# A change to a kernel

A Trainium2 kernel in raw Bass. Each change is traced through the code before it is run; then its result is given, and at the end why.

## The inputs

From the reference program:

~~~python
D_MODEL = 1024
BATCH = 1
SEQ = 512
DEPTH = 2
HEAD_DIM = 64
A_HEADS = 8
A_KV_HEADS = 2
A_GROUP = A_HEADS // A_KV_HEADS
A_WINDOW = 128
A_BLOCK = 128
A_BAND_BLOCKS = 3
B_HEADS = 8
GRID_W = 64
B_MAX_ROWS = 8
B_WIN_C = 16
B_QBLOCK_C = 16
B_KBAND_C = 32
FFN_HIDDEN = -(-8 * D_MODEL // (3 * 256)) * 256
ROPE_THETA = 10000.0
EPS = 1e-6
NEG = -1e30
A_Q_W = A_HEADS * HEAD_DIM
A_KV_W = A_KV_HEADS * HEAD_DIM
B_W = B_HEADS * HEAD_DIM
IN_WIDTHS = [A_Q_W, A_KV_W, A_KV_W, B_W, B_W, B_W, D_MODEL, D_MODEL]
IN_COLS = sum(IN_WIDTHS)
IN_SPLITS = np.cumsum(IN_WIDTHS)[:-1].tolist()
RET_HEADS = 4
RET_HEAD_DIM = 128
RET_WIDTH = RET_HEADS * RET_HEAD_DIM
RET_CHUNK = 128
ROPE_BASE = 10000.0
HGRN_HEADS = 4
HGRN_HEAD_DIM = 128
HGRN_WIDTH = HGRN_HEADS * HGRN_HEAD_DIM
HGRN_CHUNK = 32
CONV_WIDTH = 512
CONV_KERNEL = 31
N_BRANCH = 3
D_FF = 2816
FFN_CONV_KERNEL = 3
ALPHA = (2.0 * DEPTH) ** 0.25
BETA = (8.0 * DEPTH) ** -0.25
LN_EPS = 1e-5
D_IN = sum(IN_SEGMENTS)
def setup_inputs(seed=0):
    out = dict(first_inputs(seed))
    for name, value in second_inputs(seed + 1).items():
        if name != "x":
            out[name + "_2"] = value
    return out
def setup_inputs(seed=0):
    import zlib
    import numpy as np
    out = dict(_drawn_inputs(seed))
    spreads = {}
    factors = {'attn_norm_g': 2.806,
     'q_norm_a': 8.0,
     'k_norm_a': 8.0,
     'sink_a': 8.0,
     'q_norm_b': 6.513,
     'k_norm_b': 6.383,
     'conv_ln_g_2': 2.845,
     'conv_ln_b_2': 2.936}
    for name, (base, spread) in spreads.items():
        noise = np.random.default_rng([zlib.crc32(name.encode()), seed]).standard_normal(out[name].shape)
        drawn = base * np.exp(spread * noise) if base else spread * noise
        out[name] = __import__('jax').numpy.asarray(drawn.astype(out[name].dtype))
    for name, factor in factors.items():
        out[name] = (out[name] * factor).astype(out[name].dtype)
    return out
~~~

## The kernel

This version passes the check below. Parts that the changes do not touch are left out, as marked.

~~~python
# ... lines 1 to 3 stand in the diff
P = 128
SEQ = 512
TT = SEQ // P
D = 1024
DC = D // P
DEPTH = 2
PANEL = 2048
RAW_SLOTS = 3
HI_SLOTS = 2
EPS1 = 1e-6
EPS2 = 1e-5
NEG = -1e30
ALPHA = (2.0 * DEPTH) ** 0.25
FFN_CHUNKS = 22
FFN_PARTS = ((0, 8), (8, 8), (16, 6))
A_HEADS = 8
REL_ROW, REL_ROWS, REL_PAD = 31, 15, 16
# ... lines 21 to 37 left out
V2, NV2 = offsets(VEC2)
# ... lines 39 to 45 left out
    def mark(self, eng, *names):
        self.count[eng] += 1
        for name in names:
            assert name not in self.found, name
            self.found[name] = (eng, self.count[eng])
        return self.sems[eng], 1
    def after(self, *name):
        if self.known is None:
            return self.sems["pe"], 1
        eng, count = self.known[name]
        return self.sems[eng], count
class Ring:
    def __init__(self, n, first=0):
        self.n, self.first, self.i, self.owner, self.slot, self.prev = n, first, 0, {}, {}, {}
    def take(self, name):
        s = self.first + self.i % self.n
        self.i += 1
        assert name not in self.slot, name
        self.slot[name], self.prev[name] = s, self.owner.get(s)
        self.owner[s] = name
class Schedule:
    def __init__(self):
        self.items, self.loads, self.splits = [], [], 0
        self.wide, self.small, self.long = Ring(3, 0), Ring(4, 3), Ring(1, 7)
# ... lines 70 to 73 left out
    def add(self, *item):
        self.items.append(item)
# ... lines 76 to 87 left out
    def bias(self, l, h):
        self.loads.append(("bias", (l, h), 0, None))
    def ada_rows(self, l, j):
# ... lines 91 to 97 stand in the diff
        self.last_use[n] = cols[-1][1]
        if k_outer:
# ... lines 100 to 108 stand in the diff
        for i, (cc, job) in enumerate(cols):
            for k0 in range(0, nk, size):
                def piece(i=i, cc=cc, job=job, k0=k0):
# ... lines 112 to 121 left out
    def temp(self, ring, n, name):
        self.tmp.setdefault(ring, Ring(n)).take(name)
    def bank(self, job):
        return next(r.slot[job] for r in (self.wide, self.small, self.long) if job in r.slot)
# ... lines 126 to 138 left out
def rms_chunk(s, l, w, c):
    s.add("h", l, w, c)
    rms_sum(s, l, w, c)
# ... lines 142 to 144 left out
def schedule_one():
# ... lines 146 to 165 left out
    for l in range(DEPTH):
# ... lines 167 to 209 left out
        def gap(pieces=1):
# ... lines 211 to 295 left out
                bias_pair(g + 1)
# ... lines 297 to 303 stand in the diff
    return s
# ... lines 305 to 324 left out
def mixer_panels():
# ... lines 326 to 333 left out
    ahead = ret[0] + ret[1] + conv(0) + ret[2] + conv(1) + ret[3] + conv(2) + hgrn[0] + conv(3) + hgrn[1]
# ... lines 335 to 357 stand in the diff
            s.product(n, 8, 256, [(i, ("fg", l, c)) for i, c in enumerate(cs)], ("H", l, "ffn"), k_outer=(u0 + j == 0))
            n += 1
            if root and u0 + j == 0:
                root()
            between()
            for c in cs:
                s.temp("fs", 2, ("fs", l, c))
                s.temp("fa", 2, ("fa", l, c))
                s.temp("silu", 4, ("silu", l, c))
                s.add("evfg", l, c)
            if root:
                for c in cs:
                    s.add("gated", l, c)
            s.product(n, 8, 256, [(i, ("fu", l, c)) for i, c in enumerate(cs)], ("H", l, "ffn"))
            n += 1
            between()
            for c in cs:
# ... lines 375 to 396 stand in the diff
    ahead, behind = mixer_panels()
    narrow = {i: NARROW_WORDS for i in range(PANELS2 - 4, PANELS2)}
    narrow.update({i: PROJ_WORDS for i, p in enumerate(ahead + behind) if p[0] == "yp"})
# ... lines 400 to 405 stand in the diff
                s.temp("hf", 2, ("hf", l, "mix", k))
                s.add("h", l, "mix", k)
# ... lines 408 to 471 left out
        for i, (kind, a, b) in enumerate(ahead + behind):
# ... lines 473 to 492 left out
            else:
                cols, rhs, nk, then = [(j, ("yp", l, a, b + j)) for j in range(2)], ("Y", l, MIX_FROM[a]), 4, mixed
            if i == 0:
                s.product(n, nk, 256, cols, rhs, k_outer=True)
                for _, job in cols:
                    then(job)
            else:
                for piece in s.lazy_product(n, nk, 256, cols, rhs, then):
                    piece()
# ... lines 502 to 530 stand in the diff
    def __init__(self, nc, tag, at, end):
        self.nc, self.tag, self.at, self.end = nc, tag, at, end
    def put(self, name, shape, dtype=F32, size=4):
        words = int(np.prod(shape[1:]))
        t = self.nc.alloc_sbuf_tensor_at(f"{name}_{self.tag}", shape, dtype, offset=self.at)
        self.at += (words * size + 31) // 32 * 32
        assert self.at <= self.end, (name, self.at, self.end)
        return t
# ... lines 539 to 543 left out
    def again(self, start, end):
        return Map(self.nc, self.tag, start, end)
# ... lines 546 to 558 left out
class Common:
    def __init__(self, nc, tag, s, steps, keep, mem, landed):
        self.nc, self.tag, self.s, self.steps, self.keep, self.landed = nc, tag, s, steps, keep, landed
# ... lines 562 to 564 left out
        self.wlo = [over.put(f"wlo{i}", [P, PANEL], R32) for i in range(RAW_SLOTS)]
        self.whi = [mem.put(f"whi{i}", [P, PANEL], R32) for i in range(HI_SLOTS)]
        self.Hhi = mem.put("Hhi", [P, DC, SEQ], R32)
        self.Hlo = mem.put("Hlo", [P, DC, SEQ], R32)
    def reuse(self, eng, name):
        prev = self.s.before(name)
        if prev is not None:
            eng.wait_ge(*self.steps.after("free", prev))
    def load_panels(self, sp, weights, load_bias=None, load_cond=None, load_ada=None, load_x=None, load_masks=None):
        for kind, src, words, n in self.s.loads:
# ... lines 575 to 589 left out
    def split_hi(self, act, n, words):
# ... lines 591 to 593 left out
        self.nc.scalar.activation(self.whi[n % HI_SLOTS][:, 0:words], self.raw[n % RAW_SLOTS][:, 0:words],
                                  ACT.Copy).then_inc(*self.steps.mark("act", ("whi", n)))
    def split_lo(self, dve, n, words):
        dve.wait_ge(*self.steps.after("whi", n))
        self.nc.vector.tensor_tensor(self.wlo[n % RAW_SLOTS][:, 0:words], self.raw[n % RAW_SLOTS][:, 0:words],
                                     self.whi[n % HI_SLOTS][:, 0:words].bitcast(F32),
                                     ALU.subtract).then_inc(*self.steps.mark("dve", ("wlo", n)))
    def products(self, pe, seen, n, width, pieces, nk, rhs):
        whi = self.whi[n % HI_SLOTS][:, 0:PANEL].rearrange("p (k n) -> p k n", n=width)
        wlo = self.wlo[n % RAW_SLOTS][:, 0:PANEL].rearrange("p (k n) -> p k n", n=width)
        if ("w", n) not in seen:
# ... lines 605 to 633 stand in the diff
        return self.s.tmp[ring].slot[name]
    def root(self, act, dve, job, rs, scale, eps):
        nc, steps = self.nc, self.steps
        tile = self.rs[self.slot("rs", rs)][:]
        if act is not None:
            self.reuse(act, rs)
            act.wait_ge(*steps.after(*job))
            nc.scalar.activation(tile, self.out_of(job)[:], ACT.Sqrt, bias=self.keep.eps[eps][:, 0:1],
                                 scale=scale).then_inc(*steps.mark("act", ("root",) + rs, ("free", job)))
        if dve is not None:
            dve.wait_ge(*steps.after("root", *rs))
            nc.vector.reciprocal(tile, tile).then_inc(*steps.mark("dve", ("recip",) + rs))
        return tile
def gate_stage(k, act, l, br, c):
    s, steps = k.s, k.steps
    job, sg = ("gate", l, br, c), ("sg", l, br, c)
# ... lines 650 to 654 left out
    nc, steps = k.nc, k.steps
    job, sg, ym, mt = ("yp", l, br, c), ("sg", l, br, c), ("ym", l, c), ("mt", l, br, c)
# ... lines 657 to 660 left out
        dst, name = (y, ym) if br == 0 else (k.mt[k.slot("mt", mt)][:], mt)
# ... lines 662 to 675 left out
    nc, steps = k.nc, k.steps
# ... lines 677 to 683 left out
def build_tables(nc, dve, act, steps, name, pos_i, inv, tmp, cos, sin, known_pos):
# ... lines 685 to 696 left out
        for f, (turn, dst) in enumerate(((0.25, cos), (0.0, sin))):
# ... lines 698 to 721 left out
    if act is not None:
        for f, dst in enumerate((cos, sin)):
            act.wait_ge(*steps.after(name, f, 7))
            nc.scalar.activation(dst, rs[f % len(rs)], ACT.Sin).then_inc(*steps.mark("act", (name, f)))
class Keep:
    def __init__(self, nc, mem):
        self.X = mem.put("X", [P, DC, SEQ])
        self.mod = mem.put("mod", [P, DEPTH, 48])
# ... lines 730 to 744 stand in the diff
    with ExitStack() as ctx:
# ... lines 746 to 748 left out
        steps = Steps(sems, known)
# ... lines 750 to 755 left out
        mem = io["mem"]("b1")
        keep = io["keep"]
        k = Common(nc, "b1", s, steps, keep, mem, landed)
        k.bank = [ctx.enter_context(t) for t in psum_banks(nc, "b1")]
        bd64 = mem.put("bd64", [P, P])
        rot64 = mem.put("rot64", [P, P])
        vec = mem.put("vec", [P, DEPTH, NV1])
# ... lines 763 to 766 left out
        ulow = mem.at
        k.Uhi, k.Ulo = mem.put("Uhi", [P, DC, SEQ], R32), mem.put("Ulo", [P, DC, SEQ], R32)
        area = mem.at
        QA, KD, VA = mem.put("QA", [P, 4, SEQ]), mem.put("KD", [P, 2, SEQ]), mem.put("VA", [P, TT, P])
# ... lines 771 to 774 left out
        QB, KB, VB = mem.put("QB", [P, 4, SEQ]), mem.put("KB", [P, 4, SEQ]), mem.put("VB", [P, TT, 4 * P])
# ... lines 776 to 781 left out
        qa, RX, EQ = mem.put("qa", [P, SEQ]), mem.put("RX", [P, SEQ]), mem.put("EQ", [P, SEQ])
        k.rs = [qa, mem.put("rs", [P, SEQ])]
# ... lines 784 to 788 left out
        vf, k.sq = shared("vf", ulow + 3 * upper, 2), shared("sq", ulow + 3 * upper + upper // 2, 2)
        t1, t2 = shared("t1", sc_at, 2), shared("t2", sc_at + upper // 2, 1)[0]
        k.ym = shared("ym", area, 7) + [ym7]
        mm = mem.again(area_b, bm_at)
        k.Mhi, k.Mlo = mm.put("Mhi", [P, DC, SEQ], R32), mm.put("Mlo", [P, DC, SEQ], R32)
# ... lines 794 to 801 left out
        after, mark, slot, reuse = steps.after, steps.mark, k.slot, k.reuse
        X = keep.X
# ... lines 804 to 808 left out
        def vcol(l, name, c=0):
            j = V1[name] + c
            return vec[:, l, j:j + 1]
# ... lines 812 to 861 left out
                        nc.gpsimd.tensor_tensor(qa[:], qa[:], k.sq[slot("sq", ("sq", l, w, c))][:], ALU.add)\
# ... lines 863 to 892 left out
        def _(act):
# ... lines 894 to 900 left out
            for kind, *a in s.items:
# ... lines 902 to 909 left out
                elif kind == "ssq":
# ... lines 911 to 918 left out
                    nc.scalar.activation(dst, X[:, c], ACT.Square).then_inc(*mark("act", ("sq", l, w, c)))
                elif kind == "rstd":
                    l, w = a
                    act.wait_ge(*after("ss", l, w))
# ... lines 923 to 926 left out
                    nc.scalar.activation(RX[:], k.out_of(("ss", l, w))[:], ACT.Sqrt, bias=keep.eps[EPS1][:, 0:1],
                                         scale=1.0 / D).then_inc(*mark("act", ("norm", l, w), ("free", ("ss", l, w))))
                elif kind == "h":
                    l, w, c = a
                    if l > 0 or w == "ffn":
                        act.wait_ge(*after("x", l, w, c))
                    elif c % (DC // X_PARTS) == 0:
# ... lines 934 to 940 stand in the diff
                        continue
# ... lines 942 to 1011 left out
        def _(dve):
            dve.wait_ge(gain_landed, 16)
            for kind, *a in s.items:
# ... lines 1015 to 1023 left out
                elif kind == "rstd":
                    l, w = a
                    if w == "attn":
                        dve.wait_ge(*after("ss", l, w))
                        nc.vector.tensor_scalar(EQ[:], k.out_of(("ss", l, w))[:], EPS1 / D, EPS1 * EPS1, ALU.mult,
                                                ALU.add).then_inc(*mark("dve", ("eq", l)))
                    dve.wait_ge(*after("norm", l, w))
# ... lines 1031 to 1037 stand in the diff
                        .then_inc(*mark("dve", ("h", l, w, c)))
                elif kind == "evz":
# ... lines 1040 to 1066 left out
                    nc.vector.scalar_tensor_tensor(out=rs, in0=k.out_of(("ss", l, c))[:], scalar=1.0 / 64, in1=EQ[:],
                                                   op0=ALU.mult, op1=ALU.add)\
# ... lines 1069 to 1240 left out
                    nc.tensor.matmul(k.out_of(("ss", l, w))[:], keep.ones[:], qa[:], start=True, stop=True)\
# ... lines 1242 to 1246 left out
                    nc.tensor.matmul(k.out_of(("ss", l, c))[:], bd64[:], k.sq[slot("sq", ("sq", l, c))][:],
                                     start=True, stop=True).then_inc(*mark("pe", ("ss", l, c), ("free", ("sq", l, c))))
# ... lines 1249 to 1317 left out
def block_two(nc, io, known):
    from contextlib import ExitStack
    s = schedule_two()
    with ExitStack() as ctx:
# ... lines 1322 to 1324 left out
        steps = Steps(sems, known)
        landed = [sem(f"panel_landed{i}") for i in range(RAW_SLOTS)]
        const_landed, table_landed, out_landed = sem("const_landed"), sem("table_landed"), sem("out_landed")
        mem, keep, d, end = io["mem"]("b2"), io["keep"], io["dram"], io["end"]
        k = Common(nc, "b2", s, steps, keep, mem, landed)
        k.bank = [ctx.enter_context(t) for t in psum_banks(nc, "b2")]
# ... lines 1331 to 1336 stand in the diff
        ulo_at = mem.at
        k.Ulo = mem.put("Ulo", [P, 12, SEQ], R32)
        cos, sin = mem.put("cos", [P, SEQ]), mem.put("sin", [P, SEQ])
        area = mem.at
# ... lines 1341 to 1347 left out
        RQ, RK, VV, GG = ([mem.put(f"{n}{i}", [P, SEQ]) for i in range(2)] for n in ("RQ", "RK", "VV", "GG"))
# ... lines 1349 to 1353 left out
        k.sq = [mem.put(f"sq{i}", [P, SEQ]) for i in range(2)]
        k.rs = [mem.put(f"rs{i}", [P, SEQ]) for i in range(2)]
# ... lines 1356 to 1361 left out
        TL = mem.again(um.at - SEQ * 4, um.at).put("TL", [P, SEQ])
        hf = [mem.again(ulow + i * SEQ * 4, ulow + (i + 1) * SEQ * 4).put(f"hf{i}", [P, SEQ]) for i in range(2)]
# ... lines 1364 to 1369 stand in the diff
        fs, fa = ([ff.put(f"{n}{i}", [P, SEQ]) for i in range(2)] for n in ("fs", "fa"))
        silu = [ff.put(f"silu{i}", [P, SEQ]) for i in range(4)]
        fw, fv = ([ff.put(f"{n}{i}", [P, SEQ]) for i in range(2)] for n in ("fw", "fv"))
        tab = mem.again(past_tables, end)
        tab_tmp = [tab.put(f"tab{i}", [P, SEQ]) for i in range(3)]
        invt = tab.put("inv", [P, 1])
        after, mark, slot, reuse = steps.after, steps.mark, k.slot, k.reuse
        X, nv, act_e, ng, nt = keep.X, nc.vector, nc.scalar, nc.gpsimd, nc.tensor
# ... lines 1378 to 1380 left out
        def buf(name):
            return ring[name[0]][slot(name[0], name)][:]
        def vcol(l, name, c=0):
            j = V2[name] + c
# ... lines 1385 to 1390 stand in the diff
            return ap.rearrange("p (b two l) -> p b two l", two=2, l=L)
# ... lines 1392 to 1401 left out
        def _(sp):
# ... lines 1403 to 1405 left out
            for dst, src in loads:
                sp.dma_start(dst, src).then_inc(const_landed, 16)
            k.load_panels(sp, d["w2"])
            for c in range(DC):
                sp.wait_ge(*after("xn", DEPTH - 1, "ffn", c))
                sp.dma_start(d["out"][:, c], X[:, c]).then_inc(out_landed, 16)
            sp.wait_ge(out_landed, 16 * DC)
        @block.gpsimd
        def _(pool):
            for kind, *a in s.items:
# ... lines 1416 to 1425 stand in the diff
                                ("hf", l, w, c))
# ... lines 1427 to 1451 left out
        def _(act):
# ... lines 1453 to 1457 left out
            for kind, *a in s.items:
# ... lines 1459 to 1523 left out
                elif kind == "evmix":
                    if a[1:] == [2, 0]:
# ... lines 1526 to 1539 stand in the diff
                    act.wait_ge(*after(*job))
                    reuse(act, dst)
                    act_e.activation(buf(dst), k.out_of(job)[:], ACT.Identity, bias=vcol(l, "fconv_b", ch),
                                     scale=vcol(l, "fconv_w", 3 * ch + 2)).then_inc(*mark("act", dst))
                    if kind == "evfg":
                        act.wait_ge(*after("ft", l, "fa", c, 0))
                        reuse(act, ("fs", l, c))
                        act_e.activation(buf(("fs", l, c)), buf(dst), ACT.Sigmoid).then_inc(*mark("act", ("fs", l, c)))
# ... lines 1548 to 1552 left out
        def _(dve):
            dve.wait_ge(const_landed, 16 * NCONST2)
            nv.memset(lb[:, 0], 0.0).then_inc(*mark("dve", ("lb0",)))
            nv.memset(oml[:, 0], 1.0).then_inc(*mark("dve", ("oml0",)))
            j0, j1 = V2["lb0"], V2["lb1"]
            nv.tensor_tensor(lb[:, 1], vec[:, 0, j1:j1 + 4], vec[:, 0, j0:j0 + 4], ALU.subtract)\
# ... lines 1559 to 1564 stand in the diff
                if kind == "split":
# ... lines 1566 to 1578 stand in the diff
                    z, job, sg = k.out_of(("z", l, t, i))[:], ("z", l, t, i), ("st", l, t, i)
# ... lines 1580 to 1631 left out
                    nv.tensor_tensor(acc[:, c], acc[:, c], buf(("rs", l)), ALU.mult).then_inc(*mark("dve", *names))
# ... lines 1633 to 1743 left out
                elif kind == "evout" or kind == "evdown":
                    l, c = a[0], a[-1]
                    w, part = ("mix", 0) if kind == "evout" else ("ffn", a[1])
# ... lines 1747 to 1782 stand in the diff
                    y, z = buf(dst), k.out_of(job)
                    dve.wait_ge(*after(*dst))
                    for tap in (1, 0):
# ... lines 1786 to 1789 left out
                        dve.wait_ge(*after("ft", l, dst[0], c, tap))
                    if kind == "evfg":
                        reuse(dve, ("silu", l, c))
                        dve.wait_ge(*after("fs", l, c))
                        nv.tensor_tensor(buf(("silu", l, c)), y, buf(("fs", l, c)), ALU.mult)\
                            .then_inc(*mark("dve", ("silu", l, c), ("free", ("fs", l, c)), ("free", dst)))
# ... lines 1796 to 1801 left out
        def _(pe):
            pe.wait_ge(const_landed, 16 * NCONST2)
            seen = set()
            for kind, *a in s.items:
# ... lines 1806 to 1876 left out
                elif kind == "hpv":
# ... lines 1878 to 1887 left out
                    mm.then_inc(*mark("pe", job, ("free", ("at", l, b, h)), ("free", ("VV", l, b, h))))
                elif kind == "cmean":
                    l = a[0]
                    reuse(pe, job)
                    for c in range(4):
                        pe.wait_ge(*after("cv", l, c, CONV_K - 1))
                        mm = nt.matmul(k.out_of(job)[:], keep.ones[:], acc[:, c], start=(c == 0), stop=(c == 3))
                    mm.then_inc(*mark("pe", job))
                elif kind == "css":
                    l = a[0]
                    reuse(pe, job)
                    for c in range(4):
                        sq = ("sq", l, "c", c)
                        pe.wait_ge(*after(*sq))
# ... lines 1902 to 1918 stand in the diff
    ones = np.ones((P, P), np.float32)
    bd64 = np.kron(np.eye(2), np.ones((64, 64))).astype(np.float32)
    def rotation(half):
# ... lines 1922 to 1949 left out
    nk, width = (rows[1] - rows[0]) // P, P * len(cols)
    part = w[rows[0]:rows[1]].reshape(nk, P, -1, P)[:, :, list(cols)]
# ... lines 1952 to 1979 left out
        for kind, u, v in sum(mixer_panels(), []):
# ... lines 1981 to 2003 left out
    pad = np.zeros(REL_PAD, np.float32)
# ... lines 2005 to 2019 left out
    keep = Keep(nc, low)
# ... lines 2021 to 2036 left out
~~~

## The check

Each version is built for the chip and then run in the instruction-level simulator with its race detector on. The run must end, and the outputs must be finite and agree with the reference within bounds. A version can fail by a data race, a semaphore race, a deadlock, NaN or inf, wrong values, a read of memory that it has not written, or a refusal by the build. The simulator fills memory that was never written with NaN and refuses most reads of bytes that still belong to an earlier tile.

## Change 1, to the kernel above

~~~diff
--- before.py
+++ after.py
@@ -1,3 +1,4 @@
+import itertools
 import numpy as np
 import concourse.bass as bass
 from concourse import mybir
@@ -91,7 +92,7 @@
         if j == 0:
             self.loads.append(("cond", l, 0, None))
         self.loads.append(("ada", (l, j), 0, None))
-    def product(self, n, nk, width, cols, rhs, k_outer=False):
+    def product(self, n, nk, width, cols, rhs, k_outer=False, midway=None):
         self.begin(n)
         for _, job in cols:
             self.wide.take(job)
@@ -100,9 +101,12 @@
             steps = [(k, cc, job) for k in range(nk) for cc, job in cols]
         else:
             steps = [(k, cc, job) for cc, job in cols for k in range(nk)]
-        half = len(steps) // 4
-        self.add("mm", n, width, steps[:half], nk, rhs)
+        quarter, half = len(steps) // 4, len(steps) // 2
+        self.add("mm", n, width, steps[:quarter], nk, rhs)
         self.split_ahead(n + 1)
+        self.add("mm", n, width, steps[quarter:half], nk, rhs)
+        if midway:
+            midway()
         self.add("mm", n, width, steps[half:], nk, rhs)
     def lazy_product(self, n, nk, width, cols, rhs, then=None, size=4):
         self.last_use[n] = cols[-1][1]
@@ -297,7 +301,7 @@
         gap(len(todo))
         n = mix_pieces(s, todo, n, l, 1)
         gap(len(todo))
-        n = out_stages(s, n, l, lambda c: rms_chunk(s, l, "ffn", c), ada_panel, at_once=True)
+        n = out_stages(s, n, l, lambda c: rms_chunk(s, l, "ffn", c), ada_panel)
         n = ffn_stages(s, n, l, (lambda c: rms_chunk(s, l + 1, "attn", c)) if l + 1 < DEPTH else None, ada_panel,
                        root=lambda: rms_root(s, l, "ffn"))
         assert ada_done
@@ -335,23 +339,17 @@
     ahead += hgrn[2] + mixed(0, 0, (0,)) + hgrn[3] + mixed(0, 0, (1,)) + mixed(1, 0)
     return ahead, mixed(2, 0) + mixed(0, 1) + mixed(1, 1) + mixed(2, 1)
 MIX_FROM = (0, 8, 4)
-def out_stages(s, n, l, summed, between=lambda: None, at_once=False):
+def out_stages(s, n, l, column, between=lambda: None, halfway=None):
     for p in range(4):
-        s.product(n, 8, 256, [(j, ("out", l, 2 * p + j)) for j in range(2)], ("M", l), k_outer=(p == 0))
+        s.product(n, 8, 256, [(j, ("out", l, 2 * p + j)) for j in range(2)], ("M", l), k_outer=(p == 0),
+                  midway=halfway if p == 2 else None)
         n += 1
         between()
         for c in (2 * p, 2 * p + 1):
             s.add("evout", l, c)
-            if at_once:
-                summed(c)
-        for c in (2 * p - 2, 2 * p - 1):
-            if c >= 0 and not at_once:
-                summed(c)
-    if not at_once:
-        summed(6)
-        summed(7)
+            column(c)
     return n
-def ffn_stages(s, n, l, summed, between=lambda: None, root=None):
+def ffn_stages(s, n, l, column, between=lambda: None, root=None, halfway=None):
     for part, (u0, nu) in enumerate(FFN_PARTS):
         for j in range(nu // 2):
             cs = [u0 + 2 * j, u0 + 2 * j + 1]
@@ -375,22 +373,16 @@
                 s.temp("fw", 2, ("fw", l, c))
                 s.temp("fv", 2, ("fv", l, c))
                 s.add("evfu", l, part, c)
-        last = part == len(FFN_PARTS) - 1 and summed
+        last = part == len(FFN_PARTS) - 1
         for p in range(4):
             s.product(n, nu, 256, [(j, ("down", l, part, 2 * p + j)) for j in range(2)], ("U", l, part),
-                      k_outer=(p == 0))
+                      k_outer=(p == 0), midway=halfway if last and p == 2 else None)
             n += 1
             between()
             for c in (2 * p, 2 * p + 1):
                 s.add("evdown", l, part, c)
-                if last and root:
-                    summed(c)
-            for c in (2 * p - 2, 2 * p - 1):
-                if last and c >= 0 and not root:
-                    summed(c)
-        if last and not root:
-            summed(6)
-            summed(7)
+                if last and column:
+                    column(c)
     return n
 def schedule_two():
     s = Schedule()
@@ -400,6 +392,7 @@
     plan_panels(s, PANELS2, narrow)
     n = 0
     for l in range(DEPTH):
+        s.add("pad", l)
         if l == 0:
             s.add("tables", 0)
             for k in range(DC):
@@ -502,29 +495,37 @@
                     if i < len(ahead):
                         gap()
             n += 1
-        n = out_stages(s, n, l, lambda c: mean_sum(s, l, "mix", c))
+        n = out_stages(s, n, l, lambda c: ln_column(s, l, "mix", c), halfway=lambda: ln_half(s, l, "mix"))
         if l + 1 < DEPTH:
             s.add("tables", l + 1)
         layer_norm_stages(s, l, "mix", (l, "ffn"))
-        n = ffn_stages(s, n, l, lambda c: mean_sum(s, l, "ffn", c))
+        n = ffn_stages(s, n, l, lambda c: ln_column(s, l, "ffn", c), halfway=lambda: ln_half(s, l, "ffn"))
         layer_norm_stages(s, l, "ffn", (l + 1, "mix") if l + 1 < DEPTH else None)
     return s
-def mean_sum(s, l, w, c):
-    if c == 0:
-        s.small.take(("mn", l, w))
-    s.add("lnsum", l, w, c)
+def ln_half(s, l, w):
+    s.small.take(("mh", l, w))
+    s.add("lnhalf", l, w)
+SQUARED = (0, 1, 4, 2, 3, 5, 6)
+def ln_column(s, l, w, c):
+    for i in {4: (0, 1), 5: (2, 3)}.get(c, ()):
+        s.add("lnc", l, w, i)
+    for i in {4: (0, 1, 4), 5: (2, 3, 5), 6: (6,), 7: (7,)}.get(c, ()):
+        if i > 0:
+            s.temp("sq", 2, ("sq", l, w, i))
+        s.add("lnsq", l, w, i)
 def layer_norm_stages(s, l, w, after):
+    s.small.take(("mn", l, w))
     s.small.take(("ss", l, w))
+    s.temp("rs", 2, ("rs", l, w))
+    s.add("lnend", l, w)
     for k in range(DC):
-        s.temp("sq", 2, ("sq", l, w, k))
-        s.add("lnc", l, w, k)
-    s.temp("rs", 2, ("rs", l, w))
-    s.add("rstd", l, w)
-    for k in range(DC):
-        s.add("lnx", l, w, k)
         if after:
             s.temp("hf", 2, ("hf", *after, k))
-            s.add("h", *after, k)
+        s.add("lnx", l, w, k, after)
+        if after and k > 0:
+            s.add("lnlo", *after, k - 1)
+    if after:
+        s.add("lnlo", *after, DC - 1)
 def psum_banks(nc, tag):
     return [nc.psum_tensor(f"bank{b}_{tag}", [P, 512], F32) for b in range(8)]
 class Map:
@@ -605,29 +606,39 @@
             seen.add(("w", n))
             pe.wait_ge(*self.steps.after("whi", n))
             pe.wait_ge(*self.steps.after("wlo", n))
-        for k, cc, job in pieces:
-            xhi, xlo, ready = self.operand(rhs, k)
-            if k == 0:
-                self.reuse(pe, job)
-            if ready not in seen:
-                seen.add(ready)
-                pe.wait_ge(*self.steps.after(*ready))
-            out = self.bank[self.s.bank(job)][:]
-            cols = slice(cc * P, (cc + 1) * P)
-            self.nc.tensor.matmul(out, whi[:, k, cols], xhi, start=(k == 0), stop=False)
-            self.nc.tensor.matmul(out, whi[:, k, cols], xlo, start=False, stop=False)
-            mm = self.nc.tensor.matmul(out, wlo[:, k, cols], xhi, start=False, stop=(k == nk - 1))
-            if k == nk - 1:
-                mm.then_inc(*self.steps.mark("pe", job))
+        for k, group in itertools.groupby(pieces, key=lambda p: p[0]):
+            group = list(group)
+            xhi, xlo, hi_ready, lo_ready = self.operand(rhs, k)
+            if hi_ready not in seen:
+                seen.add(hi_ready)
+                pe.wait_ge(*self.steps.after(*hi_ready))
+            for _, cc, job in group:
+                if k == 0:
+                    self.reuse(pe, job)
+                out, cols = self.bank[self.s.bank(job)][:], slice(cc * P, (cc + 1) * P)
+                self.nc.tensor.matmul(out, whi[:, k, cols], xhi, start=(k == 0), stop=False)
+                self.nc.tensor.matmul(out, wlo[:, k, cols], xhi, start=False, stop=False)
+            if lo_ready not in seen:
+                seen.add(lo_ready)
+                pe.wait_ge(*self.steps.after(*lo_ready))
+            for _, cc, job in group:
+                out, cols = self.bank[self.s.bank(job)][:], slice(cc * P, (cc + 1) * P)
+                mm = self.nc.tensor.matmul(out, whi[:, k, cols], xlo, start=False, stop=(k == nk - 1))
+                if k == nk - 1:
+                    mm.then_inc(*self.steps.mark("pe", job))
     def operand(self, rhs, k):
         if rhs[0] == "H":
-            return self.Hhi[:, k], self.Hlo[:, k], ("h",) + rhs[1:] + (k,)
+            name = ("h",) + rhs[1:] + (k,)
+            return self.Hhi[:, k], self.Hlo[:, k], ("hi",) + name, name
         if rhs[0] == "Y":
             c = rhs[2] + k
-            return self.Uhi[:, c], self.Ulo[:, c], ("y", rhs[1], c, "split")
+            name = ("y", rhs[1], c, "split")
+            return self.Uhi[:, c], self.Ulo[:, c], name, name
         if rhs[0] == "M":
-            return self.Mhi[:, k], self.Mlo[:, k], ("m", rhs[1], k)
-        return self.Uhi[:, k], self.Ulo[:, k], ("u", rhs[1], FFN_PARTS[rhs[2]][0] + k)
+            name = ("m", rhs[1], k)
+            return self.Mhi[:, k], self.Mlo[:, k], ("hi",) + name, name
+        name = ("u", rhs[1], FFN_PARTS[rhs[2]][0] + k)
+        return self.Uhi[:, k], self.Ulo[:, k], ("hi",) + name, name
     def out_of(self, job):
         return self.bank[self.s.bank(job)]
     def slot(self, ring, name):
@@ -730,15 +741,6 @@
         self.ident = mem.put("ident", [P, P])
         self.ones = mem.put("ones", [P, P])
         self.eps = {EPS1: mem.put("eps1", [P, 1]), EPS2: mem.put("eps2", [P, 1])}
-def square_sum(k, pe, l, w, c):
-    steps = k.steps
-    sq, job = ("sq", l, w, c), ("ss", l, w)
-    if c == 0:
-        k.reuse(pe, job)
-    pe.wait_ge(*steps.after(*sq))
-    names = [("free", sq)] + ([job] if c == DC - 1 else [])
-    k.nc.tensor.matmul(k.out_of(job)[:], k.keep.ones[:], k.sq[k.slot("sq", sq)][:], start=(c == 0), stop=(c == DC - 1),
-                       skip_group_check=True).then_inc(*steps.mark("pe", *names))
 def block_one(nc, io, known, banks=None):
     from contextlib import ExitStack
     s = schedule_one()
@@ -934,7 +936,7 @@
                         act.wait_ge(x_landed[c * X_PARTS // DC], 16)
                     nc.scalar.activation(k.Hhi[:, c], X[:, c], ACT.Identity,
                                          scale=vcol(l, "attn_g" if w == "attn" else "ffn_g", c))\
-                        .then_inc(*mark("act", ("hhi", l, w, c)))
+                        .then_inc(*mark("act", ("hi", "h", l, w, c)))
                 elif kind == "evz":
                     l, c = a
                     if c == 5 or c >= 14:
@@ -1031,7 +1033,7 @@
                     nc.vector.reciprocal(RX[:], RX[:]).then_inc(*mark("dve", ("rnorm", l, w)))
                 elif kind == "h":
                     l, w, c = a
-                    dve.wait_ge(*after("hhi", l, w, c))
+                    dve.wait_ge(*after("hi", "h", l, w, c))
                     nc.vector.scalar_tensor_tensor(
                         out=k.Hlo[:, c], in0=X[:, c], scalar=vcol(l, "attn_g" if w == "attn" else "ffn_g", c),
                         in1=k.Hhi[:, c].bitcast(F32), op0=ALU.mult, op1=ALU.subtract)\
@@ -1331,6 +1333,7 @@
         rot128 = mem.put("rot128", [P, P])
         vec = mem.put("vec", [P, DEPTH, NV2])
         lb, oml = mem.put("lb", [P, DEPTH, 4]), mem.put("oml", [P, DEPTH, 4])
+        coef = mem.put("coef", [P, 3, 4, 8])
         ulow = mem.at
         k.Uhi = mem.put("Uhi", [P, 12, SEQ], R32)
         mem.at += 512
@@ -1364,6 +1367,9 @@
         PAD = CONV_K - 1
         Up = mem.again(ulow + 8 * SEQ * 4, ulo_at).put("Up", [P, 4, PAD + SEQ])
         acc = mem.again(ulo_at + 8 * SEQ * 4, area).put("acc", [P, 4, SEQ])
+        lnb = mem.again(ulow + 8 * SEQ * 4, ulo_at)
+        qa, xa, sx, m2 = (lnb.put(n, [P, SEQ]) for n in ("qa", "xa", "sx", "m2"))
+        msb = mem.again(ulo_at + 8 * SEQ * 4, area).put("msb", [P, SEQ])
         mm_ = mem.again(past_tables, end)
         k.Mhi, k.Mlo = mm_.put("Mhi", [P, DC, SEQ], R32), mm_.put("Mlo", [P, DC, SEQ], R32)
         ff = mem.again(past_tables, end)
@@ -1385,6 +1391,9 @@
             return vec[:, l, j:j + 1]
         def modcol(l, j):
             return keep.mod[:, l, j:j + 1]
+        NORMS = {(0, "mix"): (0, "ln1", 0, 24), (0, "ffn"): (1, "ln2", 1, 0), (1, "mix"): (2, "ln1", 1, 24)}
+        def normed(l, w, part, c):
+            return coef[:, NORMS[l, w][0], part, c:c + 1]
         def tile(t, n=1):
             return slice(t * P, (t + n) * P)
         def halves(ap, L):
@@ -1416,10 +1425,41 @@
                 if kind == "tables":
                     l = a[0]
                     if l > 0:
-                        pool.wait_ge(*after("x", l - 1, "mix", DC - 1))
+                        pool.wait_ge(*after("xc", l - 1, "mix", DC - 1))
                         pool.dma_start(decay[:], d["decay"]).then_inc(table_landed, 16)
                     pool.dma_start(level[:], d["level"]).then_inc(table_landed, 16)
+                elif kind == "pad":
+                    l = a[0]
+                    if l > 0:
+                        pool.wait_ge(*after("xr", l - 1, "ffn", DC - 1))
                     ng.memset(Up[:, :, 0:PAD], 0.0).then_inc(*mark("pool", ("pad", l)))
+                elif kind in ("evout", "evdown") and 1 <= a[-1] <= 3 and (kind == "evout" or a[1] == len(FFN_PARTS) - 1):
+                    l, w, c = a[0], "mix" if kind == "evout" else "ffn", a[-1]
+                    pool.wait_ge(*after("x", l, w, c))
+                    if c > 1:
+                        pool.wait_ge(*after("sx", l, w, c - 1))
+                    ng.tensor_tensor(sx[:], X[:, 0] if c == 1 else sx[:], X[:, c], ALU.add)\
+                        .then_inc(*mark("pool", ("sx", l, w, c)))
+                elif kind == "lnsq" and a[2] not in (0, 7):
+                    l, w, c = a
+                    i = SQUARED.index(c)
+                    pool.wait_ge(*after("sq", l, w, c))
+                    if i == 1:
+                        pool.wait_ge(*after("sq", l, w, 0))
+                    else:
+                        pool.wait_ge(*after("qa", l, w, SQUARED[i - 1]))
+                    ng.tensor_tensor(qa[:], qa[:], k.sq[slot("sq", ("sq", l, w, c))][:], ALU.add)\
+                        .then_inc(*mark("pool", ("qa", l, w, c), ("free", ("sq", l, w, c))))
+                    if c >= 5:
+                        if c == 6:
+                            pool.wait_ge(*after("xa", l, w, 5))
+                        ng.tensor_tensor(xa[:], X[:, 4] if c == 5 else xa[:], X[:, c], ALU.add)\
+                            .then_inc(*mark("pool", ("xa", l, w, c)))
+                elif kind == "lnend":
+                    l, w = a
+                    pool.wait_ge(*after("ms", l, w))
+                    for c in range(1, DC):
+                        ng.tensor_tensor(X[:, c], X[:, c], msb[:], ALU.subtract).then_inc(*mark("pool", ("xm", l, w, c)))
                 elif kind == "h":
                     l, w, c = a
                     split_stage(k, pool, "pool", buf(("hf", l, w, c)), k.Hhi[:, c], k.Hlo[:, c], None, ("h", l, w, c),
@@ -1526,14 +1566,34 @@
                         for c in (7, 11):
                             act.wait_ge(*after("y", a[0], c, "split"))
                     mix_stage(k, act, "act", a[0], a[1], 2, a[2])
-                elif kind == "lnc":
+                elif kind == "lnsq":
                     l, w, c = a
-                    reuse(act, ("sq", l, w, c))
+                    dst = qa[:] if c == 0 else buf(("sq", l, w, c))
+                    if c > 0:
+                        reuse(act, ("sq", l, w, c))
                     act.wait_ge(*after("xc", l, w, c))
-                    act_e.activation(buf(("sq", l, w, c)), X[:, c], ACT.Square).then_inc(*mark("act", ("sq", l, w, c)))
-                elif kind == "rstd":
+                    act_e.activation(dst, X[:, c], ACT.Square).then_inc(*mark("act", ("sq", l, w, c)))
+                elif kind == "lnend":
                     l, w = a
-                    k.root(act, None, ("ss", l, w), ("rs", l, w), 1.0 / D, EPS2)
+                    mn, rs = k.out_of(("mn", l, w))[:], ("rs", l, w)
+                    act.wait_ge(*after("mn", l, w))
+                    act_e.activation(m2[:], mn, ACT.Square, scale=1.0 / D).then_inc(*mark("act", ("m2", l, w)))
+                    act_e.activation(msb[:], mn, ACT.Copy, scale=1.0 / D).then_inc(*mark("act", ("ms", l, w)))
+                    act.wait_ge(*after("var", l, w))
+                    act_e.activation(buf(rs), buf(rs), ACT.Sqrt, bias=keep.eps[EPS2][:, 0:1])\
+                        .then_inc(*mark("act", ("root", l, w)))
+                elif kind == "lnx":
+                    l, w, c, to = a
+                    act.wait_ge(*after("xr", l, w, c))
+                    if to:
+                        act_e.activation(k.Hhi[:, c], X[:, c], ACT.Identity, bias=normed(l, w, 1, c),
+                                         scale=normed(l, w, 0, c)).then_inc(*mark("act", ("hi", "h", *to, c)))
+                        reuse(act, ("hf", *to, c))
+                        act_e.activation(buf(("hf", *to, c)), X[:, c], ACT.Identity, bias=normed(l, w, 1, c),
+                                         scale=normed(l, w, 0, c)).then_inc(*mark("act", ("hf", *to, c)))
+                    else:
+                        act_e.activation(X[:, c], X[:, c], ACT.Identity, bias=vcol(l, "ln2_b", c),
+                                         scale=vcol(l, "ln2_g", c)).then_inc(*mark("act", ("xn", l, w, c)))
                 elif kind == "evfg" or kind == "evfu":
                     l, c = a[0], a[-1]
                     job, dst, ch = (("fg", l, c), ("fa", l, c), c) if kind == "evfg" else (("fu", l, c), ("fw", l, c), 22 + c)
@@ -1559,6 +1619,15 @@
                 .then_inc(*mark("dve", ("lbd0",)))
             nv.tensor_tensor(oml[:, 1], vec[:, 0, j1:j1 + 4], vec[:, 0, j0:j0 + 4], ALU.subtract)\
                 .then_inc(*mark("dve", ("lbdiff",)))
+            for (l, w), (j, ln, to, m) in NORMS.items():
+                g, b = (vec[:, l, V2[ln + x]:V2[ln + x] + 8] for x in ("_g", "_b"))
+                scale, shift = keep.mod[:, to, m + 8:m + 16], keep.mod[:, to, m:m + 8]
+                nv.tensor_tensor(coef[:, j, 0], g, scale, ALU.mult).then_inc(*mark("dve", ("coef", j, 0)))
+                nv.tensor_tensor(coef[:, j, 1], b, scale, ALU.mult).then_inc(*mark("dve", ("coef", j, 1)))
+                nv.tensor_scalar(coef[:, j, 2], g, ALPHA, None, ALU.mult).then_inc(*mark("dve", ("coef", j, 2)))
+                nv.tensor_scalar(coef[:, j, 3], b, ALPHA, None, ALU.mult).then_inc(*mark("dve", ("coef", j, 3)))
+                dve.wait_ge(*after("coef", j, 1))
+                nv.tensor_tensor(coef[:, j, 1], coef[:, j, 1], shift, ALU.add).then_inc(*mark("dve", ("coef", j, 4)))
             build_tables(nc, dve, None, steps, "tab2", pos_i[:], invt[:, 0:1], [t[:] for t in tab_tmp], cos[:], sin[:],
                          (const_landed, 16 * NCONST2))
             for kind, *a in s.items:
@@ -1566,13 +1635,8 @@
                     k.split_lo(dve, *a)
                 elif kind == "h":
                     l, w, c = a
-                    m = 0 if w == "mix" else 24
                     reuse(dve, ("hf", l, w, c))
-                    if w == "ffn":
-                        dve.wait_ge(*after("xn", l, "mix", c))
-                    elif l > 0:
-                        dve.wait_ge(*after("xn", l - 1, "ffn", c))
-                    nv.tensor_scalar(buf(("hf", l, w, c)), X[:, c], modcol(l, m + 8 + c), modcol(l, m + c), ALU.mult,
+                    nv.tensor_scalar(buf(("hf", l, w, c)), X[:, c], modcol(l, 8 + c), modcol(l, c), ALU.mult,
                                      ALU.add).then_inc(*mark("dve", ("hf", l, w, c)))
                 elif kind == "evp":
                     l, t, i = a
@@ -1747,36 +1811,61 @@
                     job = ("out", l, c) if kind == "evout" else ("down", l, part, c)
                     last = kind == "evout" or part == len(FFN_PARTS) - 1
                     g = modcol(l, (16 if w == "mix" else 40) + c)
+                    ready = ("xp", l, part - 1, c)
                     if part == 0:
-                        nv.tensor_scalar(X[:, c], X[:, c], ALPHA, None, ALU.mult).then_inc(*mark("dve", ("xa", l, w, c)))
-                        dve.wait_ge(*after("xa", l, w, c))
-                    else:
-                        dve.wait_ge(*after("xp", l, part - 1, c))
+                        ready = ("scaled", l, w, c)
+                        if l == 0 and w == "mix":
+                            nv.tensor_scalar(X[:, c], X[:, c], ALPHA, None, ALU.mult).then_inc(*mark("dve", ready))
+                        else:
+                            by = (l, "mix") if w == "ffn" else (l - 1, "ffn")
+                            nv.tensor_scalar(X[:, c], X[:, c], normed(*by, 2, c), normed(*by, 3, c), ALU.mult, ALU.add)\
+                                .then_inc(*mark("dve", ready))
+                    name, names = ("xp", l, part, c), []
+                    if last and c < 4:
+                        name = ("x", l, w, c)
+                    elif last:
+                        dve.wait_ge(*after(*ready))
+                        dve.wait_ge(*after("mh", l, w))
+                        ready = ("xs", l, w, c)
+                        names = [("free", ("mh", l, w))] if c == DC - 1 else []
+                        nv.scalar_tensor_tensor(out=X[:, c], in0=k.out_of(("mh", l, w))[:], scalar=-2.0 / D, in1=X[:, c],
+                                                op0=ALU.mult, op1=ALU.add).then_inc(*mark("dve", ready, *names))
+                        name = ("xc", l, w, c)
+                    dve.wait_ge(*after(*ready))
                     dve.wait_ge(*after(*job))
                     nv.scalar_tensor_tensor(out=X[:, c], in0=k.out_of(job)[:], scalar=g, in1=X[:, c], op0=ALU.mult,
-                                            op1=ALU.add)\
-                        .then_inc(*mark("dve", ("x", l, w, c) if last else ("xp", l, part, c), ("free", job)))
+                                            op1=ALU.add).then_inc(*mark("dve", name, ("free", job)))
                 elif kind == "lnc":
                     l, w, c = a
-                    job = ("mn", l, w)
                     if c == 0:
-                        dve.wait_ge(*after(*job))
-                    names = [("xc", l, w, c)] + ([("free", job)] if c == DC - 1 else [])
-                    nv.scalar_tensor_tensor(out=X[:, c], in0=k.out_of(job)[:], scalar=-1.0 / D, in1=X[:, c],
-                                            op0=ALU.mult, op1=ALU.add).then_inc(*mark("dve", *names))
-                elif kind == "rstd":
+                        dve.wait_ge(*after("sx", l, w, 3))
+                    nv.scalar_tensor_tensor(out=X[:, c], in0=k.out_of(("mh", l, w))[:], scalar=-2.0 / D, in1=X[:, c],
+                                            op0=ALU.mult, op1=ALU.add).then_inc(*mark("dve", ("xc", l, w, c)))
+                elif kind == "lnend":
                     l, w = a
-                    k.root(None, dve, ("ss", l, w), ("rs", l, w), 1.0 / D, EPS2)
+                    rs, mn = ("rs", l, w), ("mn", l, w)
+                    reuse(dve, rs)
+                    dve.wait_ge(*after("m2", l, w))
+                    dve.wait_ge(*after("ss", l, w))
+                    nv.scalar_tensor_tensor(out=buf(rs), in0=k.out_of(("ss", l, w))[:], scalar=1.0 / D, in1=m2[:],
+                                            op0=ALU.mult, op1=ALU.subtract)\
+                        .then_inc(*mark("dve", ("var", l, w), ("free", ("ss", l, w))))
+                    nv.scalar_tensor_tensor(out=X[:, 0], in0=k.out_of(mn)[:], scalar=-1.0 / D, in1=X[:, 0],
+                                            op0=ALU.mult, op1=ALU.add).then_inc(*mark("dve", ("xm", l, w, 0), ("free", mn)))
+                    dve.wait_ge(*after("root", l, w))
+                    nv.reciprocal(buf(rs), buf(rs)).then_inc(*mark("dve", ("recip", l, w)))
                 elif kind == "lnx":
-                    l, w, c = a
-                    ln = "ln1" if w == "mix" else "ln2"
+                    l, w, c, to = a
                     if c == 0:
-                        dve.wait_ge(*after("recip", "rs", l, w))
+                        dve.wait_ge(*after("recip", l, w))
+                    dve.wait_ge(*after("xm", l, w, c))
                     names = [("xr", l, w, c)] + ([("free", ("rs", l, w))] if c == DC - 1 else [])
                     nv.tensor_tensor(X[:, c], X[:, c], buf(("rs", l, w)), ALU.mult).then_inc(*mark("dve", *names))
-                    dve.wait_ge(*after("xr", l, w, c))
-                    nv.tensor_scalar(X[:, c], X[:, c], vcol(l, ln + "_g", c), vcol(l, ln + "_b", c), ALU.mult, ALU.add)\
-                        .then_inc(*mark("dve", ("xn", l, w, c)))
+                elif kind == "lnlo":
+                    l, w, c = a
+                    dve.wait_ge(*after("hf", l, w, c))
+                    nv.tensor_tensor(k.Hlo[:, c], buf(("hf", l, w, c)), k.Hhi[:, c].bitcast(F32), ALU.subtract)\
+                        .then_inc(*mark("dve", ("h", l, w, c), ("free", ("hf", l, w, c))))
                 elif kind == "evfg" or kind == "evfu":
                     l, c = a[0], a[-1]
                     job, dst, ch = (("fg", l, c), ("fa", l, c), c) if kind == "evfg" else (("fu", l, c), ("fw", l, c), 22 + c)
@@ -1902,17 +1991,26 @@
                         names = [("free", sq)] + ([job] if c == 3 else [])
                         nt.matmul(k.out_of(job)[:], keep.ones[:], buf(sq), start=(c == 0), stop=(c == 3))\
                             .then_inc(*mark("pe", *names))
-                elif kind == "lnsum":
-                    l, w, c = a
-                    out = ("mn", l, w)
-                    if c == 0:
-                        reuse(pe, out)
-                    pe.wait_ge(*after("x", l, w, c))
-                    mm = nt.matmul(k.out_of(out)[:], keep.ones[:], X[:, c], start=(c == 0), stop=(c == DC - 1))
-                    if c == DC - 1:
-                        mm.then_inc(*mark("pe", out))
-                elif kind == "lnc":
-                    square_sum(k, pe, *a)
+                elif kind == "lnhalf":
+                    l, w = a
+                    reuse(pe, ("mh", l, w))
+                    pe.wait_ge(*after("sx", l, w, 3))
+                    nt.matmul(k.out_of(("mh", l, w))[:], keep.ones[:], sx[:], start=True, stop=True)\
+                        .then_inc(*mark("pe", ("mh", l, w)))
+                elif kind == "lnend":
+                    l, w = a
+                    mn, ss = ("mn", l, w), ("ss", l, w)
+                    reuse(pe, mn)
+                    reuse(pe, ss)
+                    pe.wait_ge(*after("xa", l, w, 6))
+                    nt.matmul(k.out_of(mn)[:], keep.ones[:], xa[:], start=True, stop=False, skip_group_check=True)
+                    nt.matmul(k.out_of(ss)[:], keep.ones[:], qa[:], start=True, stop=False, skip_group_check=True)
+                    pe.wait_ge(*after("xc", l, w, 7))
+                    nt.matmul(k.out_of(mn)[:], keep.ones[:], X[:, 7], start=False, stop=True, skip_group_check=True)\
+                        .then_inc(*mark("pe", mn))
+                    pe.wait_ge(*after("sq", l, w, 7))
+                    nt.matmul(k.out_of(ss)[:], keep.ones[:], buf(("sq", l, w, 7)), start=False, stop=True,
+                              skip_group_check=True).then_inc(*mark("pe", ss, ("free", ("sq", l, w, 7))))
     return steps.found
 def constants():
     ident = np.eye(P, dtype=np.float32)
~~~

### Trace

1. Hunks in order.
- `product`: three "mm" items cut at a quarter and a half, with an optional `midway`.
- `out_stages`, `ffn_stages`: `column(c)` follows each evacuation; `halfway` at p == 2.
- `schedule_two`: "pad" item per layer; `lnhalf`, `lnc`, `lnsq`, `lnend`, `lnx`, `lnlo`; small-ring jobs mh, mn, ss.
- `products`, `operand`: separate hi and lo waits.
- `square_sum` removed; block one renames "hhi" to ("hi", "h", ...).
- Maps: `coef` 384 bytes; `qa, xa, sx, m2` over Up; `msb` over acc.
- Pool: pad, sx, qa, xa, xm. ACT: squares, m2, ms, root, Hhi, hf, final norm. DVE: coef, scaling, half centring, var, xr, Hlo. PE: lnhalf, lnend.

2. Product cuts. For 8 k and 2 columns there are 16 steps: 0..3, 4..7, 8..15. For `nu = 6` there are 12: 0..2, 3..5, 6..11. With `k_outer` the first cut falls inside k = 1; `groupby` then sees one column of k = 1 and later the other. Does any piece miss a start or a stop? `start=(k == 0)` is on the first hi matmul of each job, and `stop=(k == nk - 1)` on its last lo matmul, so each job has one of each. Within a group the two jobs are in different `wide` banks.

3. Hi/lo waits. The "H" operand needs ("hi","h",l,w,k). In block one ACT marks it. In block two layer 0 mix it comes from `split_stage`, as do the "m" and "u" names; its lines are left out, so that spelling cannot be checked. The rest come from ACT in `lnx`, and `lnlo` marks ("h",...). The xlo matmuls follow the lo wait.

4. Memory of the aliases. One tile is 2048 bytes. The Up window is 4 × 2048 + 512 = 8704 bytes; the four new tiles take 8192. They cover Uhi chunks 8..11. FFN operands use at most chunks 0..7. In the mix phase the first write is sx, after `("x", l, w, 1)`, which follows an out product that PE runs after all yp products. PE completes matmuls in order by the Trainium skill's TensorE page, so the chunk readers are past. `msb` is Ulo chunk 8, written after mn, later still. Pad columns start at words 0, 542, 1084 and 1626, over qa, xa, sx and m2; the layer-1 memset waits `("xr", 0, "ffn", 7)`, after ss consumed qa and var consumed m2.

5. Half mean. Pool: sx = X0 + X1 after x1, then + X2, then + X3, each waiting on the previous sx. PE's lnhalf sits after half of product p = 2 and waits sx 3; x3 needs only product p = 1. DVE evout 4 waits mh. Could this cycle? DVE reaches evout 3 before anything needing mh, so no.
The factor -2/D = -1/512 removes the mean of the first four columns. `lnc` 0 waits sx 3, so Pool's reads of X0..X3 are over, and evout 4 has already waited mh on DVE. The last mh reader is evout 7, which frees it.

6. Squares. Order is 0, 1, 4, 2, 3, 5, 6, 7. Slots of the two-deep ring: 1→a, 4→b, 2→a, 3→b, 5→a, 6→b, 7→a (or swapped). ACT's `reuse` for 2 waits Pool's free of 1; Pool adds in the same order. Frees exist for 1..6 on Pool and 7 on PE. `SQUARED.index` gives 1 for c = 1, which waits sq 0; every later addition waits on the previous qa. xa at c = 5 reads X4 and X5 after their squares, and at c = 6 waits xa 5. Pool touches no PSUM.

7. lnend arithmetic. Columns 0..3 sum to zero after `lnc`, so mn = X4+X5+X6 (xa) + X7 is the whole residual sum. ss = qa + sq7. Variance is ss/D − (mn/D)², the right value; eps enters as bias of the Sqrt. The order on PE: xa 6 also covers qa 6, marked before it on Pool; X7 after xc 7; sq 7 last. DVE var waits m2 and ss; ACT's root waits var; DVE's reciprocal waits root.

8. Two readers of mn. ACT reads it for m2 and again for ms. DVE waits m2, not ms, then does var and reads mn for xm 0. Is the second ACT read ordered before DVE's read? No printed wait does so. The Trainium skill's PSUM page says two engines on one bank and quadrant collide even for reads against reads. By the engine formulas ms begins right behind m2 and takes about 0.6 µs, while DVE first does var on the other bank, of similar length, so overlap is narrow or absent; it stays possible. It is not a conflict of data, since both only read.
`("free", mn)` on DVE also does not cover ms. Can a new mn owner overwrite under ACT? The ring has 4 banks: mh, mn, ss, then mh of the FFN, so the bank returns no sooner than the FFN's ss. Before that PE has waited a later ACT count through `hi_ready`. No overwrite.

9. Centring. Pool xm 1..7 wait ms. ACT's sem count for ms follows sq 7, so all ACT reads of X are over; PE's X7 read ended before mn. DVE's xm 0 writes X0 after ss, hence after sq 0. `lnx` waits recip and xm c, covering its same-engine read after write too.

10. lnx and lnlo. DVE order: lnx 0, lnx 1, lnlo 0, lnx 2, lnlo 1, ..., lnlo 7. ACT's hf 2 needs free of hf 0, marked by lnlo 0, which precedes lnx 2; no cycle. lnlo c waits hf c, whose count covers Hhi c. hf over Uhi 0..1 is dead memory then: yp and down readers ended before xr, and u splits follow products that waited all eight lo marks.

11. Residual scale. `evdown` part 0 overwrites X c, raw xr, with normed 2 and 3. ACT must have read X c: lnlo c waited hf c, and all eight precede on DVE. That wait also returns DVE its own xr. Values: alpha·g·x + alpha·b. NORMS keys needed are (0,"mix"), (0,"ffn"), (1,"mix"); all present. For H: g·scale and b·scale + shift, with offsets 24 into the same layer's FFN and 0 into the next layer. `coef` 1 waits its product before adding shift. ACT's reads come after xr, a far higher DVE count.

12. Final norm: layer 1 FFN has `after` None, so ACT waits xr, writes X with ln2 gain and bias and marks xn, which the store awaits. No hf is taken.

13. Removed waits. Tables now waits xc 7 of mix, which exists; old "x" for c ≥ 4 is no longer marked, and no printed line still asks for it. `coef` adds 384 bytes; the space total cannot be formed from what is printed.

14. Weighing. Data flow, rings and arithmetic close. The riskiest new access is DVE's xm 0 read of mn beside ACT's ms read: unordered, but two reads, with var between, and overwriting excluded by `hi_ready`. A conflict there would be the first failure, and is only possible. The forecast is a pass.

Verdict before the run: it passes the check (chance of passing: 72 in 100).

### Result

The version failed with a data race.

~~~text
PsumBankConflict: PSUM bank conflict (core 0): DVE READ(bank6_b2) and the earlier Activation READ(bank6_b2) both use PSUM bank 6, partitions 0-31, and nothing orders them: the earlier instruction is Activation instruction #915 and engine DVE is only synchronized with Activation instructions through #914.
Prior Instruction I-14982 : ACT Activation out=[dt.float32@msb_b2_13611_set:[[512, 128], [1, 512]]] in=[dt.float32@bank6_b2_set:[[512, 128], [1, 512]], 0, 0.0009765625, 0] func=ActivationFunctionType.Copy  update:S[act_steps_2]++1
Current Instruction I-17463 : DVE TensorScalarPtr out=[dt.float32@X_keep_49_set:[[4096, 128], [1, 512]]] in=[dt.float32@bank6_b2_set:[[512, 128], [1, 512]], -0.0009765625, dt.float32@X_keep_49_set:[[4096, 128], [1, 512]]] op0=AluOpType.mult reverse0=False op1=AluOpType.add reverse1=False apply_transpose=False is_tensor_scalar_addr=False is_scalar_tensor_tensor=True is_tensor_tensor_scan=False negate_second_output=False  update:S[dve_steps_2]++1
~~~

## Trying a fix

Step 8 found this fault but judged it harmless. Activation #915 is the `msb` Copy of bank6; #914 is the `m2` Square, all that DVE's wait covers before `xm` 0 reads `mn`. A wait on `ms` before that read orders them and leaves `var` where it is.

~~~diff
--- before.py
+++ after.py
@@ -1851,4 +1851,5 @@
                                             op0=ALU.mult, op1=ALU.subtract)\
                         .then_inc(*mark("dve", ("var", l, w), ("free", ("ss", l, w))))
+                    dve.wait_ge(*after("ms", l, w))
                     nv.scalar_tensor_tensor(out=X[:, 0], in0=k.out_of(mn)[:], scalar=-1.0 / D, in1=X[:, 0],
                                             op0=ALU.mult, op1=ALU.add).then_inc(*mark("dve", ("xm", l, w, 0), ("free", mn)))
~~~

ACT issues the `ms` Copy after waiting only for `mn`, before it waits for `var`, so the new DVE wait cannot form a cycle. DVE's read of `mn` now follows both ACT reads, and `("free", mn)` covers them too. `mh` and `ss` are read by DVE alone in the new code. No memory or bank is added. What remains is a later fault that this message hid, in left-out lines or the reused tiles; a pass is the likelier end. Chance of passing: 80 in 100.

The patched version passed the check.

The check confirms that the added `ms` wait removes the reported conflict; the patched version was not run on a chip. It cures the fault: DVE reads `mn` only after both ACT reads, and `("free", mn)` now follows them. It excludes only the overlap of the `xm` 0 update with the Copy, which is the conflict itself; `var` stands before the new wait.

## Why change 1 failed

The Trainium skill's PSUM page decides the case: two engines on one bank and quadrant must be ordered, ScalarE reads against VectorE reads included. Before the change, DVE alone read `mn`, in `lnc`, and ACT's root read `ss`, so no order between two readers of one bank was needed here.

Harm on a chip is unclear. A collision there corrupts reads, but by the VectorE and ScalarE cycle formulas `var` takes about 658 ns and the Copy about 570 ns. The Copy probably ends first, which is an estimate and no guarantee.

The trace in hindsight. Step 8 found the exact pair and wrote "No printed wait does so", then closed it with "It is not a conflict of data, since both only read". The PSUM page that the step cited includes reads against reads, and the check reports such a pair as a data race. The step also leaned on estimated durations, although it granted that an overlap stays possible. Step 14 then ranked the fault as "only possible", although the missing wait is missing on every schedule.

Step 8 also noted that `("free", mn)` on DVE did not cover `ms`, and argued no overwrite from the ring of 4. The patched version leaves that mark on DVE, but behind the `ms` wait, so it no longer rests on that argument.

Step 2 is loose: for 16 steps the first cut, at 4, falls between k = 1 and k = 2. Only the 12-step product with `k_outer` is cut inside k = 1.

To carry over. When a change lets two engines access one PSUM bank in the same 32-partition quadrant, look for an order between every such pair of accesses; a wait that covers the other engine's first access need not cover its next. Two reads count, and an estimate of durations is no order.
